# A change to a kernel

A Trainium2 kernel in Tile. Each change is traced through the code before it is run; then its result is given, and at the end why.

## The inputs

From the reference program:

~~~python
D_MODEL = 1024
BATCH = 1
SEQ = 512
DEPTH = 1
CHUNK = 64
CONV_CH = D_MODEL
CONV_WIDTH = 31
SG_WIDTH = D_MODEL
SG_HEADS = 8
SG_HEAD_DIM = SG_WIDTH // SG_HEADS
SG_BLOCK = 128
N_GROUPS = 4
EXPERTS_PER_GROUP = 8
N_EXPERTS = N_GROUPS * EXPERTS_PER_GROUP
TOP_K = 2
D_EXPERT = D_MODEL // 2
EXPERT_BLOCK = 256
IN_COLS = 2 * CONV_CH + 2 * SG_WIDTH + 2 * D_MODEL
EPS = 1e-6
DEPTH_2 = 2
N_META = 16
MIX_WIDTH = D_MODEL
ATTN_WIDTH = MIX_WIDTH // 2
CONV_WIDTH_2 = MIX_WIDTH - ATTN_WIDTH
HEAD_DIM = 64
N_Q_HEADS = ATTN_WIDTH // HEAD_DIM
N_KV_HEADS = 2
GROUP = N_Q_HEADS // N_KV_HEADS
KV_WIDTH = N_KV_HEADS * HEAD_DIM
CONV_GROUPS = 8
CONV_K = 3
WINDOW = 128
BLOCK = 128
LEAD_PAD = BLOCK - N_META
ROPE_THETA = 500000.0
ROT_DIM = HEAD_DIM // 4
D_FF = 4 * D_MODEL
IN_WIDTH = ATTN_WIDTH + 2 * KV_WIDTH + 3 * CONV_WIDTH_2
_drawn_inputs = setup_inputs
def setup_inputs(seed=0):
    out = dict(first_inputs(seed))
    for name, value in second_inputs(seed + 1).items():
        if name != "x":
            out[name + "_2"] = value
    return out
def setup_inputs(seed=0):
    import zlib
    import numpy as np
    out = dict(_drawn_inputs(seed))
    spreads = {}
    factors = {'sg_ln_g': 8.712,
     'b_sg': 18.482,
     'b_router_group': 50.854,
     'b_router_expert': 31.675,
     'sinks_2': 8.0,
     'conv_b': 3.312,
     'conv_ln_g': 5.864,
     'conv_ln_b': 6.898,
     'b_conv_out': 2.813,
     'sg_ln_b': 23.046,
     'b_sg_out': 3.339,
     'b_out': 3.79,
     'norm_ffn_g': 5.009}
    for name, (base, spread) in spreads.items():
        noise = np.random.default_rng([zlib.crc32(name.encode()), seed]).standard_normal(out[name].shape)
        drawn = base * np.exp(spread * noise) if base else spread * noise
        out[name] = __import__('jax').numpy.asarray(drawn.astype(out[name].dtype))
    for name, factor in factors.items():
        out[name] = (out[name] * factor).astype(out[name].dtype)
    return out
~~~

## The kernel

This version passes the check below. Parts that the changes do not touch are left out, as marked.

~~~python
from collections import deque
from contextlib import ExitStack
import numpy as np
import concourse.bacc as _bacc
import concourse.bass as bass
import concourse.tile as tile
from concourse import mybir
from concourse.bass import ds
from concourse.bass_utils import run_bass_kernel_spmd
F32 = mybir.dt.float32
F32R = mybir.dt.float32r
BF16 = mybir.dt.bfloat16
# ... lines 13 to 15 left out
AX = mybir.AxisListType
PSUM = bass.MemoryType.PSUM
D = 1024
KC = 8
T = 512
# ... lines 21 to 23 left out
UNIT = 1024
NE = 32
NSTAT = 2
NHEAVY = 6
KEY = 1024
NLIGHT = 8
EARLY = 3
# ... lines 31 to 39 stand in the diff
CKS = 39
PARTS = 5
COMB = 18
CWAIT = 3
GWAIT = 2
# ... lines 45 to 51 stand in the diff
        "end": (4, 8, 10, 15, 18, 21, 1, 4, 5),
    },
    {
        "conv": (7, 14, 15, 15, 24, 24, 1, 4, 5), "mlp": (4, 8, 11, 11, 18, 20, 1, 4, 5),
# ... lines 56 to 58 left out
SLOTS = (
    {
        "norm": 40, "rows": 49, "rest": 50, "keys": 54, "q0": 59, "q1": 59, "vrows": 61, "q2": 65, "q3": 70,
# ... lines 62 to 69 left out
    {
        "norm": 40, "rows": 50, "rest": 54, "keys": 52, "q0": 55, "q1": 62, "vrows": 58, "q2": 63, "q3": 68,
# ... lines 72 to 79 left out
WARM1 = 10
# ... lines 81 to 84 left out
        self.at, n = {}, 0
# ... lines 86 to 89 left out
C1 = Cols([
    ("g_mix", 8), ("b_a1", 8), ("b_a2", 8), ("b_u", 8), ("b_ga", 8), ("b_gb", 8),
    ("conv_b", 8), ("cln_g", 8), ("cln_b", 8), ("b_co", 8), ("b_so", 8), ("b_out", 8),
    ("g_ffn", 8), ("g_fin", 8), ("g_sg", 8), ("conv_w", 8 * TAPS),
# ... lines 94 to 100 stand in the diff
    def __init__(self, nc, raw, parts, ahead):
        self.nc, self.raw, self.parts, self.ahead = nc, raw, parts, ahead
        self.todo, self.ready, self.split = deque(), deque(), 0
        self.late, self.loaded, self.lag = deque(), deque(), False
        self.n, self.spare = 0, {}
    def plan(self, *sources):
        self.todo.extend((s, True) for s in sources)
    def plan_raw(self, *sources):
        self.todo.extend((s, False) for s in sources)
    def _emit(self):
        nc = self.nc
        self.load(1)
        w, cut = self.loaded.popleft()
        if not cut:
            self.ready.append((w, None))
            return
        hi = self.parts.tile([128, UNIT], F32R, tag="whi", name="whi")
        lo = self.parts.tile([128, UNIT], F32R, tag="wlo", name="wlo")
# ... lines 119 to 124 left out
    def lower(self):
        while self.late:
            lo, w, hi = self.late.popleft()
            self.nc.vector.tensor_tensor(lo, w, hi.bitcast(F32), op=ALU.subtract)
    def begin(self, n, parts):
        src, m = [self.todo.popleft()[0] for _ in range(n)], UNIT // parts
        w = [self.raw.tile([128, UNIT], F32, tag="raw", name="raw") for _ in range(n)]
        for _ in range(n):
            self.ready.append((self.parts.tile([128, UNIT], F32R, tag="whi", name="whi"),
                               self.parts.tile([128, UNIT], F32R, tag="wlo", name="wlo")))
            self.split += 1
        pieces = [(i, slice(j * m, j * m + m)) for j in range(parts) for i in range(n)]
        self.cuts = deque((w[i], self.ready[i], s) for i, s in pieces)
        return [lambda i=i, s=s: self.nc.sync.dma_start(w[i][:, s], src[i][:, s]) for i, s in pieces]
    def cut(self, n):
        for _ in range(n):
            w, (hi, lo), s = self.cuts.popleft()
            self.nc.scalar.activation(hi[:, s], w[:, s], AF.Copy)
            self.nc.vector.tensor_tensor(lo[:, s], w[:, s], hi[:, s].bitcast(F32), op=ALU.subtract)
    def load(self, n):
        while self.todo and len(self.loaded) < n:
            src, cut = self.todo.popleft()
# ... lines 147 to 158 stand in the diff
        if u[1] is not None:
            self.split -= 1
        return u
    def prefetch(self, n):
        while (self.todo or self.loaded) and (not self.ready or self.split < n and len(self.ready) - self.split < 6):
            self._emit()
class Kernel:
    def __init__(self, tc, a, dbg=None):
        self.tc, self.nc, self.a, self.dbg = tc, tc.nc, a, dbg or {}
        self.bg = deque()
    def run_bg(self, n):
        while n > 0 and self.bg:
            n -= self.bg.popleft()()
    def split(self, hi, lo, src):
        self.nc.scalar.activation(hi, src, AF.Copy)
        self.nc.vector.tensor_tensor(lo, src, hi.bitcast(F32), op=ALU.subtract)
    def mm3(self, out, whi, wlo, xhi, xlo, first, last):
        mm = self.nc.tensor.matmul
        mm(out, whi, xhi, start=first, stop=False)
        mm(out, whi, xlo, start=False, stop=False)
        mm(out, wlo, xhi, start=False, stop=last)
    def dense(self, ps, x, w=None, ks=range(KC)):
# ... lines 181 to 184 left out
    def mm3x(self, out, shi, slo, whi, wlo, first, last):
        mm = self.nc.tensor.matmul
        mm(out, shi, whi, start=first, stop=False)
        mm(out, shi, wlo, start=False, stop=False)
        mm(out, slo, whi, start=False, stop=last)
# ... lines 190 to 211 left out
        self.nc.tensor.matmul(ps, self.ones, diag, start=True, stop=True)
    def consts(self, pool):
# ... lines 214 to 216 left out
        self.ones = pool.tile([128, 128], F32, name="ones")
# ... lines 218 to 231 left out
    def cst(self, name, n=None):
        o, w = CS.at[name]
        return self.cs[:, o:o + (n or w)]
    def col(self, name, i):
        o, _ = C1.at[name]
        return self.c1[:, o + i:o + i + 1]
    TT = [(i * 128, 128) for i in range(NT)]
    def chunk(self, name, dt=F32):
        return self.ck.tile([128, T], dt, tag="ck", bufs=CKS, name=name)
    def bank(self, name, shape=(128, T)):
        return self.ps.tile(list(shape), F32, tag="bank", bufs=8, name=name)
    def block1(self, x1):
        nc, tc, a, ws = self.nc, self.tc, self.a, self.ws
        chunk, bank, col = self.chunk, self.bank, self.col
        tt, ts, stt, act = nc.vector.tensor_tensor, nc.vector.tensor_scalar, nc.vector.scalar_tensor_tensor, nc.scalar.activation
        mm = nc.tensor.matmul
        bg, lanes, due, state = deque(), deque(), [], {"credit": 0.0}
# ... lines 249 to 270 left out
        held = []
# ... lines 272 to 279 left out
        def later(steps, f):
            due.append([steps, f])
# ... lines 282 to 287 left out
        def products(ps, x, ahead=4):
# ... lines 289 to 295 left out
        with ExitStack() as es:
            rp = es.enter_context(tc.tile_pool(name="rp1", bufs=1, side="right", reuse_waits="tile"))
            def tmp(name, dt=F32):
                return rp.tile([128, T], dt, tag="tmp", bufs=5, name=name)
            def small(name):
                return rp.tile([128, NT], F32, tag="small", bufs=4, name=name)
# ... lines 302 to 310 left out
            xg, xn, sq, acc = [], [], [], tmp("acc")
# ... lines 312 to 338 left out
                act(rp.tile([128, 1], F32, name="early"), self.eps, AF.Sigmoid)
# ... lines 340 to 350 left out
            rows = {}
# ... lines 352 to 355 left out
            def padded(name):
                return rp.tile([128, T + ypad], F32, tag="A", bufs=KC, name=name)
# ... lines 358 to 392 left out
            def sum_sq():
                spend(0.6)
                first = sqs.popleft() if "acc" not in state else state["acc"]
# ... lines 396 to 431 left out
            first = []
            for c in range(KC):
                p2, p1 = bank("p"), bank("p")
                if c < EARLY:
# ... lines 436 to 442 left out
                    def early(c=c, p2=p2, p1=p1):
# ... lines 444 to 465 left out
                            return bass.AP(tensor=a["rows"].tensor, offset=a["rows"].offset + i * D + h * T, ap=[[0, n], [1, T]])
# ... lines 467 to 513 left out
            def sg_bias():
                for h in range(2):
                    pw = bank("pw")
# ... lines 517 to 519 left out
            def sg_rows(i):
                pw = bank("pw")
# ... lines 522 to 545 left out
            def head(h):
# ... lines 547 to 585 left out
            while bg or lanes or due:
# ... lines 587 to 589 left out
            def conv_out(c, p):
                stt(ga[c], p, col("b_co", c), ga[c], op0=ALU.add, op1=ALU.mult)
                tt(mixb[c], mixb[c], ga[c], op=ALU.add)
                mix.append((chunk("mh", F32R), chunk("ml", F32R)))
                self.split(*mix[c], mixb[c])
            p = [bank("p") for _ in range(3)]
# ... lines 596 to 599 left out
                    products(p[c:], yn)
                conv_out(c, p[c])
        return mix
    def mixed(self, x1, mix, rp, rt):
# ... lines 604 to 609 stand in the diff
            nc.sync.dma_start(x[c], self.a["xT"][c])
        acc, hg = self.chunk("acc"), [None] * KC
        tok = rt.tile([128, NT, D], F32, name="tok")
        pl = [self.bank("pl") for _ in range(NT)]
        def tokens(c):
# ... lines 615 to 617 left out
            p = self.bank("pt")
# ... lines 619 to 621 left out
        early = [self.bank("p") for _ in range(2)]
        w = [self.ws.get(2 - i) for i in range(2)]
        for ks in (range(KC - 1), range(KC - 1, KC)):
            for p, u in zip(early, w):
# ... lines 626 to 643 left out
                nc.scalar.activation(rp.tile([128, 1], F32, name="warm"), self.eps, AF.Sqrt)
        tokens(KC - 1)
        return acc, tok, pl
    def warm(self, n, bank=None):
        p = (bank or self.bank)("warm")
        for _ in range(n):
            self.nc.tensor.matmul(p.rearrange("p (a b) -> p a b", a=4), self.ones_b,
                                  self.ones_b[:, None, :].to_broadcast([128, 4, 128]), start=True, stop=True)
    def router(self, acc, tok, pl, rp):
        nc, a = self.nc, self.a
        V, tt = nc.vector, nc.vector.tensor_tensor
        def new(name, *shape, dt=F32, pool=None):
            return (pool or rp).tile([128] + list(shape), dt, name=name)
        def keep(name, *shape, dt=F32):
            return new(name, *shape, dt=dt, pool=self.cp)
        def first(name, vals, m, iota, n):
            e = new(name + "_e", NT, n)
            tt(e, vals, m[:, :, None].to_broadcast([128, NT, n]), op=ALU.is_equal)
            io = iota[:, None, :].to_broadcast([128, NT, n])
            tt(e, e, io, op=ALU.mult)
            i = new(name + "_i", NT)
            V.tensor_reduce(i, e, op=ALU.min, axis=AX.X)
# ... lines 666 to 674 stand in the diff
        for t in range(NT):
            V.scalar_tensor_tensor(L[:, t], pl[t][:, :n], r[:, t:t + 1], br, op0=ALU.mult, op1=ALU.add)
        hh, hl = [[None] * 2 for _ in range(NT)], [[None] * 2 for _ in range(NT)]
        for h in range(2):
            for t in range(NT):
                hh[t][h] = self.chunk("hh", F32R)
                nc.scalar.activation(hh[t][h], tok[:, t, h * 512:h * 512 + 512], AF.Copy, scale=r[:, t:t + 1])
        self.hh, self.hl = hh, hl
        def lower(h):
            for t in range(NT):
                hl[t][h] = self.chunk("hl", F32R)
                V.scalar_tensor_tensor(hl[t][h], tok[:, t, h * 512:h * 512 + 512], r[:, t:t + 1],
                                       hh[t][h].bitcast(F32), op0=ALU.mult, op1=ALU.subtract)
        gl, el = L[:, :, 0:4], L[:, :, 4:n].rearrange("p t (g e) -> p t g e", g=4)
        gm = new("gm", NT)
        V.tensor_reduce(gm, gl, op=ALU.max, axis=AX.X)
        gd = new("gd", NT, 4)
        tt(gd, gl, gm[:, :, None].to_broadcast([128, NT, 4]), op=ALU.subtract)
        og = first("g", gl, gm, self.cst("g4"), 4)
        m4 = new("m4", NT, 4, 8)
        tt(m4, el, og[:, :, :, None].to_broadcast([128, NT, 4, 8]), op=ALU.mult)
        e8 = new("e8", NT, 8)
        V.tensor_reduce(e8, m4.rearrange("p t g e -> p t e g"), op=ALU.add, axis=AX.X)
        v1, v2 = new("v1", NT), new("v2", NT)
        V.tensor_reduce(v1, e8, op=ALU.max, axis=AX.X)
        o1 = first("e1", e8, v1, self.cst("e8"), 8)
        V.scalar_tensor_tensor(e8, o1, -3.0e38, e8, op0=ALU.mult, op1=ALU.add)
        V.tensor_reduce(v2, e8, op=ALU.max, axis=AX.X)
        o2 = first("e2", e8, v2, self.cst("e8"), 8)
        A = []
# ... lines 705 to 708 left out
        A = [t.rearrange("p t g e -> p t (g e)") for t in A]
        As, Ab = new("As", NT, NE), new("Ab", NT, NE, dt=BF16)
        tt(Ab, A[0], A[1], op=ALU.add)
        tt(As, A[0], A[1], op=ALU.add)
        self.warm(30)
# ... lines 714 to 722 left out
        cum, cnt = new("cum", NT, NE), new("cnt", NE)
        V.tensor_copy(cum, pk[:, :NT * NE].rearrange("p (t e) -> p t e", e=NE))
        self.rw = rw = keep("rw", NT, 64)
        V.scalar_tensor_tensor(rw[:, :, 0:NE], cum, 1.0, As, op0=ALU.add, op1=ALU.mult)
# ... lines 727 to 735 stand in the diff
            nc.scalar.activation(gd, gd, AF.Exp)
            nc.scalar.activation(ex, ex, AF.Exp)
            tt(gd[:, :, 0:1], gd[:, :, 0:1], gd[:, :, 1:2], op=ALU.add)
            tt(gd[:, :, 2:3], gd[:, :, 2:3], gd[:, :, 3:4], op=ALU.add)
            gs = new("gs", NT)
            tt(gs[:, :, None], gd[:, :, 0:1], gd[:, :, 2:3], op=ALU.add)
            V.scalar_tensor_tensor(w[0], ex, 1.0, gs, op0=ALU.add, op1=ALU.mult)
            V.reciprocal(w[0], w[0])
            tt(w[1], ex, w[0], op=ALU.mult)
            tt(tw, A[0], w[0][:, :, None].to_broadcast([128, NT, NE]), op=ALU.mult)
# ... lines 746 to 770 stand in the diff
                nc.tensor.transpose(pq[:64, t * 128:(t + 1) * 128], rw[:, t], self.ident)
            rwT = self.chunk("rwT")
            nc.scalar.activation(rwT[:64], pq[:64], AF.Copy)
            self.rwT = rwT
        def placed():
            pp = self.bank("pp")
            for t in range(NT):
                nc.tensor.matmul(pp[:, t * 64:(t + 1) * 64], self.rwT[:64, t * 128:(t + 1) * 128], perm[:64],
# ... lines 779 to 782 left out
        cc = new("cc", 1)
        def keys():
            kc = new("kc", NT, NE)
            pk_ = new("pkey", NE)
            V.tensor_scalar(pk_, pos, float(KEY), None, op0=ALU.mult)
            V.scalar_tensor_tensor(junk, cnt, 1.0, self.cst("eye32"), op0=ALU.mult, op1=ALU.mult, accum_out=cc)
            tt(kc, cum, pk_[:, None, :].to_broadcast([128, NT, NE]), op=ALU.add)
            for i in range(2):
                tt(tw, A[i], kc, op=ALU.mult)
                k = keep(f"key{i}", NT)
                V.tensor_reduce(k, tw, op=ALU.add, axis=AX.X)
                self.key.append(k)
            for i in range(2):
                kd.append(self.chunk("kd"))
                self.diag(kd[i], self.key[i], self.TT)
        def keys_rows(i):
            pb, kb = self.bank("pb"), self.chunk("keyb")
# ... lines 800 to 807 stand in the diff
            over, self.nov, self.oov = new("over", NE), keep("nov", NE), keep("oov", NE)
            tt(over, pn[:, :NE], self.cst("cap"), op=ALU.subtract)
            V.tensor_scalar(self.nov, over, 0.0, None, op0=ALU.is_gt)
            for i in range(1, 4):
                V.scalar_tensor_tensor(self.nov, over, float(128 * i), self.nov, op0=ALU.is_gt, op1=ALU.add)
            self.ntot = keep("ntot", 1, dt=I32)
            with nc.allow_low_precision(reason="a small count"):
                V.tensor_reduce(self.ntot, self.nov, op=ALU.add, axis=AX.X)
        def starts(i):
            g = self.chunk("gt").rearrange("p (a b) -> p a b", b=NE)
            tt(g, self.cst("iota32")[:, None, :].to_broadcast([128, 16, NE]),
               self.cst("iota32")[:, i * 16:i * 16 + 16, None].to_broadcast([128, 16, NE]), op=ALU.is_lt)
            tt(g, g, self.nov[:, None, :].to_broadcast([128, 16, NE]), op=ALU.mult)
            V.tensor_reduce(self.oov[:, i * 16:i * 16 + 16], g, op=ALU.add, axis=AX.X)
# ... lines 822 to 853 stand in the diff
                        out.append(due.pop(0))
                due = [("down", g, b, k) for k in range(4)]
        return out + due
    def expert_units(self):
        we, nc = self.a["we"], self.nc
        state = {}
        def src(p, j):
            def get():
                if p < NSTAT:
                    return we[p, j]
                if p not in state:
                    state[p] = nc.sync.value_load(self.eoi[0:1, p:p + 1], min_val=0, max_val=NE - 1)
# ... lines 866 to 880 stand in the diff
        P = []
# ... lines 882 to 894 stand in the diff
    def gather(self, g, *cs):
        blocks, P = self.groups[g], self.onehot[g]
        n = 128 * len(blocks)
        pg = [self.bank("pg") for _ in cs]
        for s, src in enumerate((self.hh, self.hl)):
            for p, c in zip(pg, cs):
                for t in range(NT):
                    self.nc.tensor.matmul(p[:, :n], src[t][c // 4][:, (c % 4) * 128:(c % 4) * 128 + 128],
                                          P[t], start=s == t == 0, stop=s == 1 and t == NT - 1)
        for p, c in zip(pg, cs):
            self.nc.scalar.activation(self.gathered(g, c), p[:, :n], AF.Copy)
    def gathered(self, g, c):
        n = 128 * len(self.groups[g])
        k = T // n
        return self.xg[g][c // k][:, c % k * n:c % k * n + n]
    def experts(self, x1, rp, rest):
        nc, ws = self.nc, self.ws
# ... lines 912 to 928 stand in the diff
        acc = {}
# ... lines 930 to 945 stand in the diff
            V.tensor_copy(us, acc["gu"][1])
            return gs, us
        def hidden(g, b, gs, us):
            pt = [self.bank("gT"), self.bank("uT")]
            for src, dst in zip((gs, us), pt):
                for f in range(4):
                    s = slice(f * 128, f * 128 + 128)
                    nc.tensor.transpose(dst[:, s], src[:, s], self.ident)
            h = hs[g, b] = self.chunk("hs")
            nc.scalar.activation(h, pt[0], AF.Silu)
            V.tensor_tensor(h, h, pt[1], op=ALU.mult)
# ... lines 957 to 985 stand in the diff
            else:
                both = [rp.tile([128, UNIT], F32R, tag="y", bufs=6, name="y") for _ in range(2)]
            for h in range(2):
                yh, yl = (t[:, h * T:h * T + T] for t in both)
                nc.scalar.activation(yh, py[h], AF.Copy, scale=wc)
                V.scalar_tensor_tensor(yl, py[h], wc, yh.bitcast(F32), op0=ALU.mult, op1=ALU.subtract)
                ys.append((yh, yl))
            return ys, pt
        def combine(batch, c, bank=self.bank):
            pc = bank("pc")
            last = len(batch) - 1
            for n, (ys, pt) in enumerate(batch):
                yh, yl = ys[c // 4]
                s = slice((c % 4) * 128, (c % 4) * 128 + 128)
                mm(pc, yh[:, s], pt, start=n == 0, stop=False)
                mm(pc, yl[:, s], pt, start=False, stop=n == last)
            V.tensor_tensor(x1[c], x1[c], pc, op=ALU.add)
        class Spread:
            def __init__(self):
                self.pieces, self.left, self.credit = deque(), 1, 0.0
            def put(self, pieces, slots, wait):
                self.pieces.extend(pieces)
                self.left, self.credit, self.wait = slots, 0.0, wait
            def slot(self, n=1):
                if self.pieces:
                    self.left -= n
                    self.wait -= n
                    if self.wait < 0:
                        self.credit += n * len(self.pieces) / max(self.left + n, 1)
                        self.run(int(self.credit + 1e-6))
            def run(self, n):
                for _ in range(min(n, len(self.pieces))):
                    self.credit -= 1
                    self.pieces.popleft()()
        gathers, combines = Spread(), Spread()
        def slot(n=1):
            gathers.slot(n)
            combines.slot(n)
        def later(batch):
# ... lines 1025 to 1057 stand in the diff
                    ahead = steps.index(("gu", g + 1, 0, 0)) - i
                    gathers.put([lambda g=g, c=c: self.gather(g + 1, c) for c in range(KC)]
                                + [lambda g=g: setup_weights(g + 1)], ahead - 1, GWAIT if g else 0)
# ... lines 1061 to 1071 stand in the diff
        tt, ts, stt = V.tensor_tensor, V.tensor_scalar, V.scalar_tensor_tensor
        ctr = rp.tile([128, 1], F32, name="ctr")
        V.memset(ctr, 0.0)
        n = nc.values_load(self.ntot[0:1, 0:1], min_val=0, max_val=NE + 16)
        with tc.For_i(0, n, 1):
            def new(name, *shape, dt=F32):
                return rp.tile([128] + list(shape), dt, name=name)
            d, m, kk = new("od", NE), new("om", NE), new("ok", NE)
            ts(d, self.oov, ctr, -1.0, op0=ALU.subtract, op1=ALU.mult)
            tt(m, self.nov, d, op=ALU.is_gt)
            stt(m, d, 0.0, m, op0=ALU.is_ge, op1=ALU.mult)
            stt(kk, self.cst("iota32"), float(KEY), self.cst("cap"), op0=ALU.mult, op1=ALU.add)
            stt(kk, d, 128.0, kk, op0=ALU.mult, op1=ALU.add)
            key, ef, ei = new("okey", 1), new("oef", 1), new("oei", 1, dt=I32)
            stt(kk, kk, 1.0, m, op0=ALU.mult, op1=ALU.mult, accum_out=key)
            stt(m, m, 1.0, self.eo, op0=ALU.mult, op1=ALU.mult, accum_out=ef)
# ... lines 1088 to 1090 left out
            io = self.chunk("oio")[:, :128]
            ts(io, self.cst("iota128"), key, None, op0=ALU.add)
            P, Pw, Pt = self.chunk("oP"), self.chunk("oPw"), self.chunk("oPt")
            for t in range(NT):
                s = slice(t * 128, t * 128 + 128)
                k0, k1 = (self.key[i][:, t:t + 1] for i in range(2))
                w0, w1 = (self.wts[i][:, t:t + 1] for i in range(2))
# ... lines 1098 to 1102 left out
            pw = self.bank("pw")
# ... lines 1104 to 1119 left out
            def weights(j, h):
                w = self.chunk("ow")
                nc.sync.dma_start(w, self.a["we"][ds(e, 1), j].rearrange("o p n -> (o p) n")[:, h * 512:h * 512 + 512])
                return w
# ... lines 1124 to 1138 left out
            py = [self.bank("y0"), self.bank("y1")]
# ... lines 1140 to 1142 left out
            base = new("obase", 1)
# ... lines 1144 to 1150 left out
            for c in range(KC):
                pc = self.bank("pc")
# ... lines 1153 to 1156 left out
    MID = 272
# ... lines 1158 to 1161 left out
        return self.p2.tile([128, 2, 512], F32, tag="mm", bufs=3, name=name)
# ... lines 1163 to 1175 left out
    def products(self, units, outs, x, hook=None, order=range(KC)):
        mm = self.nc.tensor.matmul
# ... lines 1178 to 1185 left out
    def parts(self, ps, meta):
# ... lines 1187 to 1190 left out
    def dense2(self, x, meta=True, hook=None):
        u, ps = self.ws.get(), self.pair("p")
        self.products([u], [self.parts(ps, meta)], x, hook)
        return self.whole(ps, meta)
    class Maker:
        def __init__(self, order, *stages):
            self.order, self.stages, self.n = list(order), stages, 0
        def step(self):
# ... lines 1199 to 1206 left out
    def leave(self, x, meta, evac, chain, make, at):
        us, ps = [self.ws.get(2) for _ in range(3)], [self.pair("p") for _ in range(3)]
# ... lines 1209 to 1227 left out
    def enter(self, x, meta, chain, makers, evac, at, order=range(KC)):
        us, ps = [self.ws.get(2 - i) for i in range(3)], [self.pair("p") for _ in range(3)]
# ... lines 1230 to 1248 left out
    class Chain:
        def __init__(self, k, mean, meta, cols=None):
            self.k, self.mean, self.meta, self.cols = k, mean, meta, cols
            self.acc = [k.c2.tile([128, k.MID], F32, tag="acc", bufs=4, name="acc") for _ in range(2)]
# ... lines 1253 to 1308 left out
                t = k.c2.tile([128, 4], F32, tag="pw", bufs=4, name="pw")
# ... lines 1310 to 1320 left out
                t = [k.c2.tile([128, 4], F32, tag="pw", bufs=4, name="pw") for _ in range(2)]
# ... lines 1322 to 1329 left out
    def col2(self, l, name, i):
        o, _ = C2.at[name]
# ... lines 1332 to 1339 left out
    def block2(self, h, left, out):
        nc, a = self.nc, self.a
        V = nc.vector
        tt, ts, stt = V.tensor_tensor, V.tensor_scalar, V.scalar_tensor_tensor
# ... lines 1344 to 1361 left out
        of, op = C1.at["g_fin"][0], C2.at["pre"][0]
# ... lines 1363 to 1382 left out
        def first(c):
# ... lines 1384 to 1397 left out
        us, ps = [self.ws.get(2 - i) for i in range(3)], [self.pair("p") for _ in range(3)]
        self.products(us, [self.parts(p, True) for p in ps], aa, first)
        early = []
# ... lines 1401 to 1439 left out
        for l in range(2):
# ... lines 1441 to 1444 left out
            later = deque()
# ... lines 1446 to 1484 left out
            def keys():
# ... lines 1486 to 1502 left out
            def scores(u, j):
# ... lines 1504 to 1507 left out
                hs = slice(2 * j, 2 * j + 2)
# ... lines 1509 to 1524 left out
            def exponentials(u, j):
                nq, ncol, pv = u.nq, u.ncol, u.pv[j]
                hs = slice(2 * j, 2 * j + 2)
                nm, sk = (u.sm[:nq, n, hs] for n in (1, 2))
                for kv in range(2):
                    S = u.S[kv][j] = self.chunk2("S")[:nq, :2 * ncol].rearrange("p (h k) -> p h k", h=2)
                    for c in range(2):
                        act(S[:, c], pv[kv][:, c], AF.Exp, bias=nm[:, c, kv:kv + 1], scale=0.125,
                            accum_out=u.sm[:nq, 3, 2 * j + c, kv:kv + 1])
# ... lines 1534 to 1559 left out
            def tile(t):
                u = Tile()
                u.nq, u.q0 = 128, NM + t * 128
                u.k0 = 0 if t == 0 else u.q0 - 128
                u.ncol = 144 if t == 0 else 256
                u.m0 = 256 - u.ncol
                own = vtok[:, t * 128:t * 128 + 128]
                if t == 0:
                    u.blocks = [(0, NM, vmeta), (NM, 128, own)]
                else:
                    u.blocks = [(0, 128, vtok[:, t * 128 - 128:t * 128]), (128, 128, own)]
                return u
# ... lines 1572 to 1693 left out
            early = []
# ... lines 1695 to 1698 left out
            pw = None
            for qt in range(4):
# ... lines 1701 to 1717 left out
                for c in range(KC if qt < 3 else 5):
# ... lines 1719 to 1727 left out
                    if qt == 2 and c == 0:
                        pw = sq.powers()
# ... lines 1730 to 1737 left out
            if last:
                def put(make):
                    def out_(hf):
                        order, normed, plus = make(hf)
# ... lines 1742 to 1752 left out
            else:
                aa, early = [None] * KC, []
# ... lines 1755 to 1775 left out
def rope_consts():
    d = np.arange(128) % 64
    pos = np.arange(528, dtype=np.float32)
    inv = np.power(np.float32(500000.0), -np.arange(0, 16, 2, dtype=np.float32) / np.float32(16)).astype(np.float32)
    ang = (pos[None, :] * inv[d % 8][:, None]).astype(np.float32).astype(np.float64)
    on = (d < 16)[:, None]
    tab = np.stack([np.where(on, np.cos(ang), 1.0), np.where(on, np.sin(ang), 0.0)], axis=1).astype(np.float32)
    rot = np.zeros((128, 128), np.float32)
# ... lines 1784 to 1788 left out
    q, j = np.arange(128)[:, None], np.arange(256)[None, :]
    ok = np.where(j < 128, j > q, j - 128 <= q)
    return tab, rot, np.where(ok, 0.0, -1.0e30).astype(np.float32)
def shape_consts():
    p, rows = np.arange(128), lambda v: np.broadcast_to(np.asarray(v), (128, len(v)))
    e = np.arange(NE)
    v = {
        "ident": p[:, None] == p, "tri": p[:, None] < p, "ii": p[:, None] % 64 == np.arange(64),
        "eye32": p[:, None] % 32 == e,
        "iota64": rows(np.arange(64)), "iota128": rows(p), "iota32": rows(e),
        "g4": rows(np.arange(4) - 4), "e8": rows(np.arange(8) - 8),
# ... lines 1800 to 1806 stand in the diff
    f = lambda n: np.asarray(i[n], dtype=np.float32)
    w_in, b_in = f("w_in")[0], f("b_in")[0]
    blocks = [w_in[:, j * D:(j + 1) * D] for j in range(6)]
    bb = [b_in[j * D:(j + 1) * D] for j in range(6)]
    cols = lambda v: v.reshape(-1, 128).T
    o = {}
    o["xT"] = np.ascontiguousarray(f("x")[0].T.reshape(KC, 128, T))
# ... lines 1814 to 1823 left out
    o["c1"] = np.concatenate([vals[n] for n in C1.at], axis=1)
    o["rows"] = np.stack([bb[3], f("sg_ln_b")[0], f("b_sg")[0].reshape(-1)])
# ... lines 1826 to 1853 left out
        c2.append(np.concatenate([v[n] for n in C2.at], axis=1))
# ... lines 1855 to 1865 left out
def body(tc, a):
    nc = tc.nc
    with ExitStack() as es:
        k = Kernel(tc, a)
        cp = es.enter_context(tc.tile_pool(name="cp", bufs=1))
        raw = es.enter_context(tc.tile_pool(name="raw", bufs=RAW))
        parts = es.enter_context(tc.tile_pool(name="parts", bufs=PARTS))
        es.enter_context(tc.manual_schedule())
        k.consts(cp)
        k.ws = Stream(nc, raw, parts, 3)
        k.ws.plan(*[a["w1"][i] for i in range(a["w1"].shape[0])])
        k.expert_units()
        k.ws.plan(*[a["w2"][i] for i in range(a["w2"].shape[0])])
# ... lines 1879 to 1883 left out
        with ExitStack() as e1:
            k.ck = e1.enter_context(tc.tile_pool(name="ck", bufs=1))
            k.ps = e1.enter_context(tc.tile_pool(name="ps", bufs=1, space=PSUM))
            mix = k.block1(x2)
# ... lines 1888 to 1893 stand in the diff
                    left = k.experts(x2, rp, rest)
        k.c2 = es.enter_context(tc.tile_pool(name="c2", bufs=1, reuse_waits="tile"))
        k.p2 = es.enter_context(tc.tile_pool(name="p2", bufs=1, space=PSUM, reuse_waits="tile"))
        k.block2(h, left, a["out"])
def kernel(**inputs):
    arrays = pack(inputs)
    nc = _bacc.Bacc("TRN2", target_bir_lowering=False, num_devices=1)
    a = {n: nc.dram_tensor(f"in_{n}", v.shape, F32, kind="ExternalInput").ap() for n, v in arrays.items()}
    a["out"] = nc.dram_tensor("out_0", [KC, 128, T], F32, kind="ExternalOutput").ap()
# ... lines 1903 to 1905 left out
    return np.ascontiguousarray(r.results[0]["out_0"].reshape(D, T).T)[None]
~~~

## The check

Each version is built for the chip and then run in the instruction-level simulator with its race detector on. The run must end, and the outputs must be finite and agree with the reference within bounds. A version can fail by a data race, a semaphore race, a deadlock, NaN or inf, wrong values, a read of memory that it has not written, or a refusal by the build. The simulator fills memory that was never written with NaN and refuses most reads of bytes that still belong to an earlier tile. Tile gives a tile its slot at its first write; tiles of one tag take their slots in the order in which the code first writes them, while other ready work may be reordered; a deadlock over slots is found when the kernel is built.

## Change 1, to the kernel above

~~~diff
--- before.py
+++ after.py
@@ -31,9 +31,12 @@
 STEP = 0.66
 LATE = 2
 LOAD = 5
+NCH = 6
 EXTRA = 6
 RING = 18
 TAIL = 8
+AHEAD = 14
+OVER = 99
 RST = 10
 POS = (1, 3, 4)
 RAW = 8
@@ -45,7 +48,7 @@
 FIRST = 4
 NFIN = 2
 SQL = 3
-ORDER = ("QH", "LH", "QH", "LH", "QH", "LH", "QL")
+ORDER = ("MH",) * 6 + ("MM",)
 TURNS = (
     {
         "conv": (4, 12, 15, 16, 24, 24, 2, 4, 8), "mlp": (6, 10, 12, 15, 14, 24, 1, 4, 6),
@@ -94,7 +97,7 @@
 ])
 CS = Cols([
     ("ident", 128), ("tri", 128), ("ii", 64), ("eye32", 32), ("iota64", 64), ("iota128", 128), ("iota32", 32),
-    ("g4", 4), ("e8", 8), ("sort", 32), ("cap", 32), ("off", 1), ("pid", 1), ("p64", 1), ("p32", 1),
+    ("g4", 4), ("e8", 8), ("sort", 32), ("cap", 32), ("off", 1), ("pid", 1), ("p64", 1), ("p3", 1),
 ])
 C2 = Cols([("pre", 8), ("post", 8), ("mpre", 8), ("mpost", 8), ("ag", 4), ("cg", 4), ("cw", 12)])
 class Stream:
@@ -147,12 +150,18 @@
             new = self.spare.get(self.n)
             w = new() if new else self.raw.tile([128, UNIT], F32, tag="raw", name="raw")
             self.n += 1
-            self.nc.sync.dma_start(w, src() if callable(src) else src)
+            s = src() if callable(src) else src
+            if isinstance(w, list):
+                for i, t in enumerate(w):
+                    self.nc.sync.dma_start(t, s[:, i * T:i * T + T])
+            else:
+                self.nc.sync.dma_start(w, s)
             self.loaded.append((w, cut))
     def take(self):
         if not self.ready:
             self._emit()
-        return self.ready.popleft()[0]
+        w = self.ready.popleft()[0]
+        return w if isinstance(w, list) else [w[:, :T], w[:, T:]]
     def get(self, ahead=None):
         self.prefetch(1 + (self.ahead if ahead is None else ahead))
         u = self.ready.popleft()
@@ -604,6 +613,8 @@
         nc = self.nc
         wr = rp.tile([128, KC, 4 + NE], F32, name="wr")
         nc.sync.dma_start(wr, self.a["wr"])
+        self.br, br = rp.tile([128, 4 + NE], F32, name="br"), self.a["br"]
+        nc.sync.dma_start(self.br, bass.AP(tensor=br.tensor, offset=br.offset, ap=[[0, 128], [1, 4 + NE]]))
         x = []
         for c in range(KC):
             x.append(self.chunk("x0"))
@@ -666,9 +677,7 @@
             o = new(name + "_o", NT, n)
             tt(o, io, i[:, :, None].to_broadcast([128, NT, n]), op=ALU.is_equal)
             return o
-        n = 4 + NE
-        br = new("br", n)
-        nc.sync.dma_start(br, bass.AP(tensor=a["br"].tensor, offset=a["br"].offset, ap=[[0, 128], [1, n]]))
+        n, br = 4 + NE, self.br
         pr, r = self.bank("pr"), new("r", NT)
         self.rstd_cols(pr, r, self.TT, acc, self.mean[:, :1])
         L = new("L", NT, n)
@@ -727,9 +736,8 @@
         V.tensor_scalar(rw[:, :, 0:NE], rw[:, :, 0:NE], -1.0, None, op0=ALU.add)
         V.tensor_copy(cnt, pn[:, :NE])
         tw, junk = new("tw", NT, NE), new("junk", NE)
-        pos, perm = new("pos", NE), new("perm", 64)
+        pos, perm, pc = new("pos", NE), new("perm", 64), new("pc", 1)
         w = self.wts = [keep("w1", NT), keep("w2", NT)]
-        gt = [self.chunk("gt") for _ in range(2)]
         def weights():
             ex = new("ex", NT)
             tt(ex, v2, v1, op=ALU.subtract)
@@ -746,25 +754,25 @@
             tt(rw[:, :, NE:], A[1], w[1][:, :, None].to_broadcast([128, NT, NE]), op=ALU.mult)
             tt(rw[:, :, NE:], rw[:, :, NE:], tw, op=ALU.add)
         def order():
-            ck = new("ck", NE)
+            ck, own = new("ck", NE), new("own", 1)
             V.scalar_tensor_tensor(ck, cnt, float(NE), self.cst("sort"), op0=ALU.mult, op1=ALU.add)
-            for i in range(2):
-                g = gt[i].rearrange("p (a b) -> p a b", b=NE)
-                tt(g, ck[:, None, :].to_broadcast([128, 16, NE]),
-                   ck[:, i * 16:i * 16 + 16, None].to_broadcast([128, 16, NE]), op=ALU.is_gt)
-                V.tensor_reduce(pos[:, i * 16:i * 16 + 16], g, op=ALU.add, axis=AX.X)
-            pc = new("pc", 1)
-            V.scalar_tensor_tensor(junk, pos, 1.0, self.cst("eye32"), op0=ALU.mult, op1=ALU.mult, accum_out=pc)
-            V.tensor_scalar(pc, pc, self.cst("off"), None, op0=ALU.add)
-            V.tensor_scalar(perm, self.cst("iota64"), pc, None, op0=ALU.is_equal)
+            V.scalar_tensor_tensor(junk, ck, 1.0, self.cst("eye32"), op0=ALU.mult, op1=ALU.mult, accum_out=own)
+            V.scalar_tensor_tensor(junk, ck, own, self.ones[:, :NE], op0=ALU.is_gt, op1=ALU.mult, accum_out=pc)
+            po = new("po_", 1)
+            V.tensor_scalar(po, pc, self.cst("off"), None, op0=ALU.add)
+            V.tensor_scalar(perm, self.cst("iota64"), po, None, op0=ALU.is_equal)
         def order_pe():
-            weights()
             po = self.bank("po")
             nc.tensor.matmul(po[:, :NE], self.cst("pid")[:NE].to_broadcast([NE, 128]), perm[:NE, :NE],
                              start=True, stop=True)
+            nc.tensor.matmul(po[:, NE:2 * NE], pc[:NE].to_broadcast([NE, 128]), self.cst("eye32")[:NE],
+                             start=True, stop=True)
+            return po
+        def order_end(po):
             self.eo, self.eoi = keep("eo", NE), keep("eoi", NE, dt=I32)
             V.tensor_copy(self.eoi, po[:, :NE])
             V.tensor_copy(self.eo, po[:, :NE])
+            V.tensor_copy(pos, po[:, NE:2 * NE])
         def rows():
             pq = self.bank("pq")
             for t in range(NT):
@@ -800,8 +808,6 @@
             nc.tensor.matmul(pb, self.ones, kd[i], start=True, stop=True)
             nc.scalar.activation(kb, pb, AF.Copy)
             self.keyb.append(kb)
-        def pause():
-            pass
         def overs():
             pn = self.bank("pn")
             nc.tensor.matmul(pn[:, :NE], cc[:NE].to_broadcast([NE, 128]), perm[:NE, :NE], start=True, stop=True)
@@ -822,32 +828,35 @@
         def begin():
             self.xg, self.onehot = {}, {}
             self.setup(0)
-            self.warm(8)
+            self.warm(12)
+            order()
             lower(0)
+            self.gather(0, 0, 1, 2, 3)
+            po = order_pe()
             lower(1)
-            self.gather(0, 0, 1, 2, 3)
-            order()
+            order_end(po)
             self.gather(0, 4, 5)
             self.gather(0, 6, 7)
-        return begin, [order_pe, rows, placed, keys, pause, pause, lambda: keys_rows(0), lambda: keys_rows(1), overs, lambda: starts(0), lambda: starts(1)]
+        return begin, ([weights, rows, placed, keys], [lambda: keys_rows(0), lambda: keys_rows(1)],
+                       [overs, lambda: starts(0), lambda: starts(1)])
     @staticmethod
     def places():
         o = NSTAT + NHEAVY
         left = {
-            "H": [[p] for p in range(NSTAT, o)],
-            "L": [[p, p + 1] for p in range(o, o + NLIGHT, 2)],
-            "Q": [list(range(p, p + 4)) for p in range(o + NLIGHT, NE, 4)],
+            "H": [[(p, 0, 128)] for p in range(NSTAT, o)],
+            "M": [[(p, 0, 64), (p + NLIGHT, 64, 32), (p + 2 * NLIGHT, 96, 32)] for p in range(o, o + NLIGHT)],
         }
-        groups = [[list(range(NSTAT))]]
+        groups = [[[(p, 64 * p, 64) for p in range(NSTAT)]]]
         for pair in ORDER:
             groups.append([left[x].pop(0) for x in pair])
         assert not any(left.values())
         return groups
     @staticmethod
     def steps(groups):
-        out, due = [], []
+        out = [("gu", 0, 0, i) for i in range(8)] + [("down", 0, 0, k) for k in range(4)]
+        due = []
         for g, blocks in enumerate(groups):
-            for b in range(len(blocks)):
+            for b in range(len(blocks) if g else 0):
                 for i in range(8):
                     out.append(("gu", g, b, i))
                     while due and i >= FIRST + (7 - FIRST) * (4 - len(due)) // 4:
@@ -866,15 +875,22 @@
                 return we[ds(state[p], 1), j].rearrange("o p n -> (o p) n")
             return get
         groups = self.groups = self.places()
-        for kind, g, b, j in self.steps(groups):
-            self.ws.plan_raw(*[src(p, j + 8 * (kind == "down")) for p in groups[g][b]])
-        first = self.a["w1"].shape[0] - 2
+        steps = [[src(p, j + 8 * (kind == "down")) for p, _, _ in groups[g][b]] for kind, g, b, j in self.steps(groups)]
+        head, steps = sum(steps[:12], []), steps[12:]
+        self.ws.plan_raw(*head[16:], *head[NCH:16], *head[:NCH])
+        for units in steps:
+            self.ws.plan_raw(*units)
+        first, n = self.a["w1"].shape[0] - 2, len(head)
         for e in range(12 * NE - TAIL):
-            i = e if e < RING else (e - EXTRA) % RING
-            if e in range(RING, RING + EXTRA) or i < RAW:
-                continue
-            tag = ("whi", "wlo")[(i - RAW) % 2]
-            self.ws.spare[first + e] = lambda tag=tag: self.ws.parts.tile([128, UNIT], F32, tag=tag, name="ew")
+            i = (e - n - EXTRA) % RING if e >= n + EXTRA else (e + RING - RAW) % RING if e < RING else None
+            if i is not None and i < RING - RAW:
+                tag = ("whi", "wlo")[i % 2]
+                self.ws.spare[first + e] = lambda tag=tag: self.ws.parts.tile([128, UNIT], F32, tag=tag, name="ew")
+        for e in range(RING, n):
+            self.ws.spare[first + e] = lambda: [self.chunk("cw") for _ in range(2)]
+    def preload(self):
+        u = [self.ws.take() for _ in range(12 * NSTAT)]
+        self.head = deque(u[-NCH:] + u[8:-NCH] + u[:8])
     def setup(self, g):
         blocks, table = self.groups[g], self.rwp if g else self.rw
         nb = len(blocks)
@@ -882,13 +898,16 @@
         for i in range(2):
             pt = self.chunk("P", F32R)[:, :2 * nb * 128].rearrange("p (t n) -> p t n", t=2)
             for b, ps in enumerate(blocks):
-                n = len(ps)
-                m = 128 // n
-                io = self.cst("iota128", m)
-                self.nc.vector.tensor_tensor(
-                    pt[:, :, b * 128:b * 128 + 128].rearrange("p t (q j) -> p t q j", q=n),
-                    io[:, None, None, :].to_broadcast([128, 2, n, m]),
-                    table[:, 2 * i:2 * i + 2, ps[0]:ps[0] + n, None].to_broadcast([128, 2, n, m]), op=ALU.is_equal)
+                for m in sorted({m for _, _, m in ps}):
+                    own = [(p, o) for p, o, n in ps if n == m]
+                    n, p, o = len(own), own[0][0], b * 128 + own[0][1]
+                    step = own[1][0] - p if n > 1 else 1
+                    io = self.cst("iota128", m)
+                    self.nc.vector.tensor_tensor(
+                        pt[:, :, o:o + n * m].rearrange("p t (q j) -> p t q j", q=n),
+                        io[:, None, None, :].to_broadcast([128, 2, n, m]),
+                        table[:, 2 * i:2 * i + 2, p:p + (n - 1) * step + 1:step, None].to_broadcast([128, 2, n, m]),
+                        op=ALU.is_equal)
             P += [pt[:, 0], pt[:, 1]]
         self.xg[g] = [self.chunk("xg") for _ in range(2 * nb)]
         self.onehot[g] = P
@@ -912,17 +931,16 @@
         V, mm = nc.vector, nc.tensor.matmul
         groups, xg, onehot = self.groups, self.xg, self.onehot
         wsl, hs = {}, {}
-        first = self.a["w1"].shape[0] - 2 + RING
+        first = self.a["w1"].shape[0] - 2 + 12 * NSTAT
         for i in range(EXTRA):
             ws.spare[first + i] = lambda: rp.tile([128, UNIT], F32, tag="y", bufs=6, name="spare")
         def setup_weights(g):
             table = self.rwp if g else self.rw
             pw = self.bank("pw")
             for b, ps in enumerate(groups[g]):
-                m = 128 // len(ps)
-                for q, p in enumerate(ps):
+                for p, o, m in ps:
                     for t in range(NT):
-                        mm(pw[q * m:q * m + m, b:b + 1], onehot[g][t][:, b * 128 + q * m:b * 128 + q * m + m].bitcast(F32),
+                        mm(pw[o:o + m, b:b + 1], onehot[g][t][:, b * 128 + o:b * 128 + o + m].bitcast(F32),
                            table[:, t, NE + p:NE + p + 1], start=t == 0, stop=t == NT - 1)
             wsl[g] = rp.tile([128, 2], F32, tag="wsl", bufs=4, name="wsl")
             V.tensor_copy(wsl[g][:, :len(groups[g])], pw[:, :len(groups[g])])
@@ -930,16 +948,14 @@
         def gu(g, b, j):
             if j == 0:
                 acc["gu"] = self.bank("gate"), self.bank("up")
-            n = len(groups[g][b])
-            m = 128 // n
-            w = [ws.take() for _ in range(n)]
+            ps = groups[g][b]
+            w = [ws.take() if g else self.head.popleft() for _ in ps]
             po = acc["gu"][j % 2]
             for kk in range(2):
                 c = 2 * (j // 2) + kk
                 x = self.gathered(g, c)[:, b * 128:b * 128 + 128]
-                for q in range(n):
-                    mm(po[q * m:q * m + m], x[:, q * m:q * m + m], w[q][:, kk * 512:kk * 512 + 512],
-                       start=c == 0, stop=c == KC - 1)
+                for (_, o, m), u in zip(ps, w):
+                    mm(po[o:o + m], x[:, o:o + m], u[kk], start=c == 0, stop=c == KC - 1)
         def gu_end():
             gs, us = self.chunk("gs"), self.chunk("us")
             nc.scalar.activation(gs, acc["gu"][0], AF.Copy)
@@ -957,29 +973,27 @@
         def to_tokens(g, b, final):
             ps = groups[g][b]
             base = rp.tile([128, 1], F32, tag="base", bufs=2, name="base")
-            V.tensor_scalar(base, self.cst({1: "pid", 2: "p64", 4: "p32"}[len(ps)]), float(ps[0] * KEY), None, op0=ALU.add)
+            V.tensor_scalar(base, self.cst({1: "pid", 2: "p64", 3: "p3"}[len(ps)]), float(ps[0][0] * KEY), None, op0=ALU.add)
             pt = ws.parts.tile([128, UNIT], F32R, tag="whi", name="PT")[:, :T] if final else self.chunk("PT", F32R)
             V.tensor_scalar(pt, self.keyb[0], base, None, op0=ALU.is_equal)
             V.scalar_tensor_tensor(pt, self.keyb[1], base, pt.bitcast(F32), op0=ALU.is_equal, op1=ALU.add)
             return pt
         def down(g, b, k, final):
-            n = len(groups[g][b])
-            m = 128 // n
+            ps = groups[g][b]
             if k == 0:
-                acc["y"] = to_tokens(g, b, final), [self.bank("y0"), self.bank("y1")]
-            pt, py = acc["y"]
-            w = [ws.take() for _ in range(n)]
+                acc["y"] = [self.bank("y0"), self.bank("y1")]
+            py = acc["y"]
+            w = [ws.take() if g else self.head.popleft() for _ in ps]
             if final and k == 0:
                 ws.load(LOAD)
             if final and k == 3:
                 ws.prefetch(LATE)
             for h in range(2):
-                for q in range(n):
+                for q, ((_, o, m), u) in enumerate(zip(ps, w)):
                     i = (h + q) % 2
-                    mm(py[i][q * m:q * m + m], hs[g, b][:, k * 128 + q * m:k * 128 + q * m + m], w[q][:, i * 512:i * 512 + 512],
-                       start=k == 0, stop=k == 3)
+                    mm(py[i][o:o + m], hs[g, b][:, k * 128 + o:k * 128 + o + m], u[i], start=k == 0, stop=k == 3)
         def down_end(g, b, final):
-            pt, py = acc["y"]
+            pt, py = to_tokens(g, b, final), acc["y"]
             ys, wc = [], wsl[g][:, b:b + 1]
             if final:
                 both = [ws.parts.tile([128, UNIT], F32R, tag=n, name="y") for n in ("whi", "wlo")]
@@ -1025,33 +1039,40 @@
             if batch:
                 combines.run(99)
                 combines.put([lambda c=c: combine(batch, c) for c in range(KC)], COMB, CWAIT)
+        early, keyrows, rest = rest
+        early = dict(zip((1, 3, 4, 5, 7), early + [lambda: setup_weights(0)]))
         rest = deque(rest)
         batch, prev = [], None
-        rest.insert(8, lambda: setup_weights(0))
         steps = self.steps(groups)
         for i, (kind, g, b, j) in enumerate(steps):
             if kind == "down":
                 final = i >= len(steps) - 4
                 if final and j == 0:
-                    later(batch)
-                    batch = []
                     combines.run(len(combines.pieces) - 5)
                     hidden(*prev)
-                    combines.run(len(combines.pieces) - 3)
+                if not g and j == 0:
+                    gathers.run(2)
+                    hidden(*prev)
+                    gathers.run(2)
+                    prev = None
                 down(g, b, j, final)
-                slot()
+                if final:
+                    combines.run(2)
+                else:
+                    slot()
+                if not g and j < 2:
+                    keyrows[j]()
                 if j == 3:
                     batch.append(down_end(g, b, final))
                     if final:
                         combines.run(99)
-                        self.warm(WARM1)
-                        self.overflow(x1, rp)
+                        self.warm(WARM1); self.overflow(x1, rp)
                         return [lambda bank, c=c: combine(batch, c, bank) for c in range(KC)]
                     if len(batch) == 2:
                         later(batch)
                         batch = []
                 continue
-            if b == 0 and j == (0 if g else POS[2] + 1):
+            if b == 0 and j == (0 if g else 5):
                 gathers.run(99)
                 if g + 1 < len(groups):
                     self.setup(g + 1)
@@ -1061,11 +1082,17 @@
             gu(g, b, j)
             if j == 1 and prev:
                 hidden(*prev)
-            if rest and (j > 1 if g else j in POS or j > POS[2]):
+            if not g and j in early:
+                early[j]()
+            if g and rest and j > 1:
                 rest.popleft()()
             slot()
             if j == 7:
                 prev = (g, b) + gu_end()
+                if (g, b) == (OVER, len(groups[g]) - 1):
+                    gathers.run(99)
+                    ws.load(AHEAD)
+                    self.overflow(x1, rp)
     def overflow(self, x1, rp):
         nc, tc = self.nc, self.tc
         V, mm = nc.vector, nc.tensor.matmul
@@ -1800,7 +1827,7 @@
         "sort": rows(NE - 1 - e + np.where(e < NSTAT, (NSTAT - e) * 2 ** 17, 0)),
         "cap": rows(np.select([e < NSTAT, e < NSTAT + NHEAVY, e < NSTAT + NHEAVY + NLIGHT], [64, 128, 64], 32)),
         "off": np.where((p >= 32) & (p < 64), 32, 0)[:, None], "pid": p[:, None], "p64": p[:, None] % 64 + KEY * (p[:, None] // 64),
-        "p32": p[:, None] % 32 + KEY * (p[:, None] // 32),
+        "p3": np.where(p < 64, p, p % 32 + KEY * np.where(p < 96, 8, 16))[:, None],
     }
     return np.concatenate([v[n] for n in CS.at], axis=1).astype(np.float32)
 def pack(i):
@@ -1888,6 +1915,7 @@
             with tc.tile_pool(name="rs", bufs=1, side="right", reuse_waits="tile") as rs:
                 with tc.tile_pool(name="rt", bufs=1, side="right", reuse_waits="tile") as rt:
                     acc, tok, pl = k.mixed(x2, mix, rs, rt)
+                    k.preload()
                     begin, rest = k.router(acc, tok, pl, rs)
                     begin()
                 with tc.tile_pool(name="rp", bufs=1, side="right", reuse_waits="tile") as rp:
~~~

### Trace

1. Hunks in order.
- Constants: `NCH = 6`, `AHEAD`, `OVER = 99`; `ORDER` becomes six "MH" and one "MM"; constant "p32" becomes "p3".
- `load` and `take`: a unit may be two `ck` chunks; `take` returns halves.
- `br`: its DMA moves into `mixed`.
- `order`, `order_pe`, `order_end`: rank by `accum_out`; two matmuls into bank `po`; `pos` is copied from PSUM.
- `begin`: reordered; three lists are returned.
- `places`, `steps`: blocks are (place, offset, rows); group 0 runs first, in full.
- `expert_units`, `preload`: 24 head units are loaded before the router, on tags raw, whi, wlo and ck.
- `setup`, `setup_weights`, `gu`, `to_tokens`, `down`, `down_end`: the new layout 64/32/32.
- Main loop of `experts`: new schedule.

2. Does the layout cover every place? `o = 8`. H holds places 2..7 with 128 rows. M holds p = 8..15 (64 rows at 0), p+8 (32 at 64) and p+16 (32 at 96). `cap` gives 64, 128, 64, 32 for the same ranges. `ORDER` takes 6+2 = 8 M and 6 H, so `assert not any(left.values())` holds. Units: (2+6+24)×12 = 384 = `12 * NE`. In `setup` an M block gives m=32: `own` = [(p+8, 64), (p+16, 96)], `step` 8, slice p+8:p+17:8, two elements, columns 64..128; m=64 gives columns 0..64. "p3" adds 8·KEY for partitions 64..95 and 16·KEY for 96..127, which matches places p+8 and p+16. Output partitions start at 0, 64 and 96, which the Trainium skill, TensorE: Matmul & The Clock Gate, lists as legal tile positions.

3. Are head units consumed in the right order? `head` is 16 gu units and 8 down units. Planned: u[0:8] = down, u[8:18] = gu 6..15, u[18:24] = gu 0..5. `u[-NCH:] + u[8:-NCH] + u[:8]` gives gu 0..5, gu 6..15, down. That is the order `popleft` needs.

4. Do the head units find slots? With e counted from `first` = W−2 (W = number of w1 units; the spare index `self.n` counts loads, and where `begin` is called is left out): e 0..7 give i = 10..17, so raw; e 8..17 give i = 0..9, five whi and five wlo; e 18..23 take 12 `ck` chunks. Down units on 8 raw, gu 6..15 on 10 parts and gu 0..5 on chunks match exactly, so expert unit 0 has e = 0. `RAW = 8` and `PARTS = 5` are filled exactly. Earlier holders are w1 units, whose last readers are the splits (raw) and the matmuls of `mixed` (whi, wlo), which need nothing from the router. Group 0 places are below `NSTAT`, so `get` returns `we[p, j]` without `self.eoi`. Then e 24..29 take tag "y" (6 of 6), registered at the start of `experts` before the first `ws.take()` of group 1; e 30..39 take parts, 40..47 raw.

5. Does tag "y" deadlock? At step 11, `down_end(0,0)` calls two `y` tiles before the six spares exist. The six spares are written at gu(1,0,0) and gu(1,0,1), three units each. Four fit beside the two `y` tiles of group 0. Spares five and six need a free slot. Spares one to three are released after the matmuls of gu(1,0,0), which need only `xg[1]` and those spares. Spares five and six take those. The group-0 `y` tiles stay until the first batch combines. Later: two blocks in a batch hold 4 tiles, one more block 2; `later` runs `combines.run(99)` before putting a new batch, but the fourth block's `down_end` writes before `later`. With COMB = 18 and CWAIT = 3, the batch put at one down_end has 12 `slot()` calls per block, 24 before the second down_end after it, so all 8 pieces are issued by then. Batches are (00,10), (11,20) up to (61,70); 15 blocks leave (7,1) as final with an empty batch. There the last batch is put just before the final steps; `combines.run(len − 5)` runs 3, `run(2)` three times finishes the rest, and the final tiles come from whi and wlo.

6. Do `ck` slots suffice (39)? At router start: `acc`, 12 cw, then hh 8 gives 21. `setup(0)`: P 2, xg 2 gives 25 at most; hl 8 gives 33. `hg`, `mix` and `x0` are released by readers inside `mixed`; the lines 615 to 643 are left out. `acc` is freed by `rstd_cols`: 32. gu j=0,1,2 free 4 cw chunks each: 20 after j=2. j=3 `rwT`; j=5 `setup(1)` P 4 and xg 4, `kd` 2: 31 at most. j=7 `gs`, `us`: 33. `hidden` adds `hs` 34 and frees two. `keyb` 2 replaces `kd`. PT adds one. The peak stays below 39. The two `gt` chunks of `order` are gone.

7. Is the new rank right? `own[p]` = ck[p%32] through `eye32`. `(ck is_gt own) * 1` summed gives the number of larger keys, as `pos` did. `accum_out=` in this form appears in `keys`, with op1 mult, and the scalar pointer `own` is fp32 SBUF at partition 0. `self.ones[:, :NE]` is fp32 from `consts`. The second matmul gives out[m, n] = Σ pc[k]·eye[k, n] = pc[n]. Both matmuls use `start=True` in one bank; the Trainium skill, PSUM — Partial Sum Buffer, says this clears bits, not data, and neither accumulates, so columns 0..32 survive.

8. Is every moved read preceded by its write? `perm`, `pc`: `order()` in `begin`, before `order_pe`. `eoi`: `order_end`, before group 1's `value_load`. `weights` at j=1, `rows` j=3, `placed` j=4 (sets `rwp`), `setup(1)` at j=5 before `keys`, which needs `pos` and `w`. `setup_weights(0)` at j=7 reads `rw[:, t, NE + p]`, written by `weights`. `gather(0, 0..3)` reads `hl[t][0]` after `lower(0)`. `keyrows` run at down j=0,1, before `to_tokens` in `down_end` at j=3. `overs` needs `cc` from `keys`; it runs at gu(1,0,2).

9. Gathers for group 1. `ahead` = 12−5 = 7, 9 pieces. `gathers.run(99)` at gu(1,0,0) flushes the remainder before `gu`; `setup_weights(1)` is the last piece. `prev = None` stops a second `hidden(0,0)` at gu(1,0,1). Banks at down(0,0): gT, uT, y0, y1, one pb, and four pg in turn, each pg freed by its copy, so 8 serve.

10. Do column groups in one bank clash? In `gu`, `start=c == 0` clears only the quadrants written: 0–1, 2, 3, which are disjoint. K is 128 rows in every matmul, so no row tiles share a bank. In `setup_weights` group b=1 starts after b=0 has finished accumulating. Due downs for the previous block come at i = 4,4,5,6, after `hidden` at j=1. `OVER = 99` never matches a group.

11. Weighing. No fault is certain. The riskiest point is slot pressure on tag "y" and the exact fill of raw and parts at `preload`; it is closed by the release of spares after gu(1,0,0) and by `self.head = deque(u[-NCH:] + u[8:-NCH] + u[:8])`, which consumes units without needing new slots. A build-time deadlock from lines left out is the remaining risk. The version is expected to pass.

Verdict before the run: it passes the check (chance of passing: 66 in 100).

### Result

The version passed the check.

## Why change 1 passed

A near version deadlocked:

~~~text
DeadlockException: Deadlock detected!
Tile oio_6709 (needed by I-6673, BassTileLoopBlock from kernel.py::1103) is waiting for a slot of tag 'ck' of pool 'ck' (bufs=39); only 26 of that tag's slots are held (by PT_6371, PT_6585, gs_6598, hh_3442, hh_3444, hh_3446, hh_3448, hh_3450, hh_3452, hh_3454, hh_3456, hl_3589, hl_3591, hl_3593, hl_3595, hl_3640, hl_3642, hl_3644, hl_3646, keyb_3907, keyb_3915, us_6599, xg_6151, xg_6152, xg_6153, xg_6154), but this control-flow block can't start until as many are free as its body uses.
If the tiles on a line above must be live at the same time, raise bufs= for their tag or give some of them another tag.
[cut]
~~~

From that version to this one:

~~~diff
--- before.py
+++ after.py
@@ -37,5 +37,5 @@
 TAIL = 8
 AHEAD = 14
-OVER = 6
+OVER = 99
 RST = 10
 POS = (1, 3, 4)
@@ -1067,5 +1067,5 @@
                     if final:
                         combines.run(99)
-                        self.warm(WARM1)
+                        self.warm(WARM1); self.overflow(x1, rp)
                         return [lambda bank, c=c: combine(batch, c, bank) for c in range(KC)]
                     if len(batch) == 2:
~~~

The place that decided is the `tc.For_i` block in `overflow`, whose body takes `ck` chunks. The rule comes from the message. As the message puts it, this control-flow block can't start until as many of the tag's slots are free as its body uses.

With `OVER = 6`, `overflow` ran just after `gu_end()` of block (6,1). The message lists 26 held chunks: 8 `hh`, 8 `hl`, 2 `keyb`, 2 `PT`, `gs`, `us` and 4 `xg`. That left 13 of 39 free, too few for the body, so `oio_6709` waited. Besides the two `keyb`, which the later `to_tokens` calls read, eight holders have readers written after the loop: `gs` and `us` wait for `hidden`, and the `xg` and `PT` (likely group 7 and batch (5,1),(6,0)) wait for `gu` and `combine`.

Here `OVER = 99` matches none of groups 0..7. The call `self.warm(WARM1); self.overflow(x1, rp)` follows the last `down_end` and `combines.run(99)`, where the starting kernel also had it. Those eight chunks have had their last readers issued by then, and the final `PT` and `y` come from `ws.parts`. At most 18 chunks stay held and 21 are free (counted, not run). The body's full chunk count is in left-out lines; the pass shows that the loop could start.

The trace in hindsight. Step 10's "`OVER = 99` never matches a group" decided it, but the trace never tied that line to the `ck` slots the loop needs. Step 6 stopped counting before `overflow`, and step 11 ranked tag "y" as the riskiest point.

Step 6 is false in "`setup(1)` P 4": `for i in range(2)` makes 2 `P` chunks. Its 31, 33 and 34 become 29, 31 and 32. Step 8 is false in "`keys`, which needs `pos` and `w`": `keys` reads `pos`, `cum`, `cnt` and `A`, and never `w`. Step 10's "K is 128 rows in every matmul" holds for `gu`, `down` and `setup_weights`, but not for every matmul: for example, the two matmuls of `order_pe` contract over `NE` = 32 rows, both from partition 0, so they still share one row tile.

Step 4's "expert unit 0 has e = 0", step 6's release of `hg`, `mix` and `x0`, and step 8's `rwp` rested on left-out lines. The pass settles the slot doubts on raw, parts, "y" and `ck`; it settles nothing about the chip.

To carry over. When a change moves or gates a call that contains `tc.For_i`, count the slots of each shared tag held at the call by tiles whose readers come later, and check that the slots left let the block start.
